# A change to a kernel

A Trainium2 kernel in raw Bass for eight cores. Each change is traced through the code before it is run; then its result is given, and at the end why.

## The inputs

From the reference program:

~~~python
D_MODEL = 2048
BATCH = 1
SEQ = 256
DEPTH = 1
MEM_LEN = 256
LRU_WIDTH = 2048
LRU_BLOCKS = 16
LRU_BLOCK_DIM = LRU_WIDTH // LRU_BLOCKS
CONV_WIDTH = 4
LRU_C = 8.0
DIFF_HEADS = 8
DIFF_HEAD_DIM = 128
DIFF_V_DIM = 2 * DIFF_HEAD_DIM
DIFF_QK_WIDTH = DIFF_HEADS * 2 * DIFF_HEAD_DIM
DIFF_WIDTH = DIFF_HEADS * DIFF_V_DIM
ROT_DIM = DIFF_HEAD_DIM // 4
ROPE_THETA = 500000.0
Q_BLOCK = 128
MEM_HEADS = 4
MEM_HEAD_DIM = 384
MEM_WIDTH = MEM_HEADS * MEM_HEAD_DIM
N_BRANCHES = 3
PEER_HEADS = 8
N_KEYS = 128
N_EXPERTS = N_KEYS * N_KEYS
PEER_TOPK = 16
PEER_KEY_DIM = 256
PEER_SUBKEY_DIM = PEER_KEY_DIM // 2
PEER_TOKEN_BLOCK = 128
DEEPNORM_ALPHA = (2 * DEPTH) ** 0.25
DEEPNORM_BETA = (8 * DEPTH) ** -0.25
LN_EPS = 1e-5
IN_SPLITS = (LRU_WIDTH, LRU_WIDTH, DIFF_QK_WIDTH, DIFF_QK_WIDTH, DIFF_WIDTH, MEM_WIDTH, N_BRANCHES * D_MODEL)
IN_WIDTH = sum(IN_SPLITS)
kernel_name = "hybrid_rglru_diffattn_memxattn_peer"
~~~

The reference program's inputs, by name, type and shape, before any split over the cores:

~~~text
x: float32 [1, 256, 2048]
mem: float32 [1, 256, 2048]
positions: int32 [1, 256]
w_in: float32 [1, 2048, 17920]
b_gate: float32 [1, 6144]
conv_w: float32 [1, 4, 2048]
conv_b: float32 [1, 2048]
lru_w_a: float32 [1, 2, 16, 128, 128]
lru_b_a: float32 [1, 2, 2048]
lru_w_i: float32 [1, 2, 16, 128, 128]
lru_b_i: float32 [1, 2, 2048]
lru_lambda: float32 [1, 2, 2048]
diff_lambda: float32 [1, 4, 128]
diff_subln: float32 [1, 256]
w_mem_kv: float32 [1, 2048, 3072]
w_branch_lru: float32 [1, 2048, 2048]
w_branch_diff: float32 [1, 2048, 2048]
w_branch_mem: float32 [1, 1536, 2048]
w_out: float32 [1, 2048, 2048]
ln1_g: float32 [1, 2048]
ln1_b: float32 [1, 2048]
peer_w_q: float32 [1, 2048, 2048]
peer_sub_keys: float32 [1, 8, 2, 128, 128]
peer_u: float32 [1, 16384, 2048]
peer_v: float32 [1, 16384, 2048]
ln2_g: float32 [1, 2048]
ln2_b: float32 [1, 2048]
~~~

## The kernel

This version passes the check below. Parts that the changes do not touch are left out, as marked.

~~~python
import math
from contextlib import ExitStack
import concourse.bass as bass
from concourse import mybir
f32, i32, u32 = mybir.dt.float32, mybir.dt.int32, mybir.dt.uint32
ALU = mybir.AluOpType
ACT = mybir.ActivationFunctionType
AX = mybir.AxisListType
P = 128
CORES = 8
D = 2048
TOK = 256
OWN = TOK // CORES
KT = D // P
KQ = 4
WIDE = 512
UNIT = KQ * WIDE
MEM = 256
MEM_HEADS, MEM_DIM = 4, 384
MEM_W = MEM_HEADS * MEM_DIM
MB = MEM_W // P
MC = MEM_DIM // P
HEADS, HD = 8, 128
VD = 2 * HD
HJ = 2 * HEADS
ROT, HALF_ROT, THETA = 32, 16, 500000.0
QSCALE, MSCALE = HD ** -0.5, MEM_DIM ** -0.5
LAM_INIT = 0.8 - 0.6 * math.exp(0.0)
ALPHA = 2.0 ** 0.25
EPS = 1e-5
PH, NK, TOPK = 8, 128, 16
HALF_H = PH // 2
REP = P // OWN
GATHERS = OWN * PH * TOPK // P
LOWEST = -3.0e38
COL_GATE, COL_AX, COL_Q, COL_K, COL_V, COL_MQ, COL_G = 0, 2048, 4096, 6144, 8192, 10240, 11776
V_CONV, V_CONVB, V_GATE, V_BA, V_LAM, V_SUB, V_LN, V_DL, V_OWN, V_ALL = 0, 64, 80, 128, 192, 224, 226, 290, 294, 302
PAIRS = 6
RAW = 2 * PAIRS
def groups_of(family, count, chunks=KQ, first=0):
    return [(family, g, j) for g in range(first, first + count) for j in range(chunks)]
# ... lines 42 to 54 left out
    order += [("out", g, j) for j in range(KQ) for g in range(4)] + groups_of("wq", 4)
    return order
ORDER = chunk_order()
NCH = len(ORDER)
AT = {c: m for m, c in enumerate(ORDER)}
BANK_N, BANK_S, BANK_W, BANK_T = (0, 1), (2, 3), (4, 5), (6, 7)
BANK_OUT = BANK_N + BANK_W
def chunk_width(m):
    return MC * WIDE if ORDER[m][0] == "mk" else KQ * MEM_DIM if ORDER[m][0] == "mv" else UNIT
AT_WORD = [0]
for _m in range(0, NCH, 2):
    AT_WORD.append(AT_WORD[-1] + chunk_width(_m) + chunk_width(_m + 1))
def result_groups():
    out, flip = [], 0
    for m, (fam, g, j) in enumerate(ORDER):
        if fam in ("ax", "k"):
            continue
        if fam == "v":
            if j == KQ - 1:
                out += [(fam, 2 * g + hh, m, BANK_N[hh], VD) for hh in range(2)]
                flip = 0
        elif fam == "out":
            if j == KQ - 1:
                out.append((fam, g, m, BANK_OUT[g], WIDE))
                flip = 0
        elif fam == "mk":
            out.append((fam, KQ * g + j, m, BANK_N[1], WIDE))
        elif fam == "q":
            if j == KQ - 1:
                out.append((fam, g, m, BANK_N[0], WIDE))
        elif j == (2 if fam == "mem" else KQ - 1):
            out.append((fam, g, m, BANK_N[flip], MEM_DIM if fam == "mv" else WIDE))
            flip ^= 1
    return out
GROUPS = result_groups()
GROUP_AT = {(fam, g): n for n, (fam, g, *_) in enumerate(GROUPS)}
ENDING = {}
for _n, _g in enumerate(GROUPS):
    ENDING.setdefault(_g[2], []).append(_n)
def before_on_bank(n):
    return max((k for k in range(n) if GROUPS[k][3] == GROUPS[n][3]), default=-1)
AX_AT = [AT["ax", i, 0] for i in range(KT)]
K_AT = [AT["k", i, 0] for i in range(KT)]
MK_END, MV_END, V_END = AT["mk", 3, 3], AT["mv", 3, 3], AT["v", 3, 3]
OUT_END, G_END, K_END = AT["out", 3, 3], AT["g", 11, 3], K_AT[-1]
LRU_DONE = AX_AT[-1] + 9
LAST = NCH + 6
MS = MK_END + 2
ME = MS + KT // 2
PM = ME + 4
DS = K_END + 4
XT = DS + 2
ON = V_END + 3
PICK, XR = (OUT_END + 8, NCH - 1), OUT_END + 9
SECOND, TURN = 2, 7
FIRST = TOPK // 2
CHOSEN = {0: 1, FIRST: 2, GATHERS // 2: 3}
LRU_LOAD = {AX_AT[2 * r] - 2 if r else 0: r for r in range(KT // 2)}
MEM_LOAD, KEY_LOAD = AX_AT[-1] + 10 + RAW, V_END + 1 + RAW
def late(n):
    fam, _, end, _, _ = GROUPS[n]
    if fam == "wq":
        return end, end, end
    if fam == "out":
        return end + 2, min(end + 2, OUT_END), min(end + 3, OUT_END + 2)
    return end + 2, end + 2, end + 3
EVAC, FOLD, TAKE = ({} for _ in range(3))
for _n in range(len(GROUPS)):
    for _table, _m in zip((EVAC, FOLD, TAKE), late(_n)):
        _table.setdefault(_m, []).append(_n)
def layer(nc, t_in, out):
    ctx = ExitStack()
    with ctx:
        def sb(name, shape, dt=f32, stack=ctx):
            return stack.enter_context(nc.sbuf_tensor(name, shape, dt))
        def sem(name):
            return ctx.enter_context(nc.semaphore(name))
        def overlaid(name, kb, *generations):
            made = []
            for gen in generations:
                with ExitStack() as st:
                    made.append([sb(n, s, d, st) for n, s, d in gen])
            sb(name, [P, kb * 256])
            return made
        raw_pair = [sb(f"raw{s}", [P, 2 * UNIT]) for s in range(PAIRS)]
        (xT,), (skT,) = overlaid(
            "held_x", 16,
            [("xT", [P, KT, TOK], f32)],
            [("skT", [P, HJ, NK], f32)])
        (kT,), (left, cand, cand2, hit, tv, ti, best, ci, cab, eb, pk, idx, gw, hdot, gl, smat, bst) = overlaid(
            "held_k", 16,
            [("kT", [P, HJ, TOK], f32)],
            [("left", [P, 2, NK], f32), ("cand", [P, TOPK * TOPK], f32),
             ("cand2", [P, TOPK * TOPK], f32), ("hit", [P, 2, TOPK, TOPK], f32), ("tv", [P, 2, TOPK], f32), ("ti", [P, 2, TOPK], u32),
             ("best", [P, TOPK], f32), ("ci", [P, TOPK], u32), ("cab", [P, 2, TOPK], u32),
             ("eb", [P, TOPK], f32), ("pk", [P, 2, TOPK], f32),
             ("idx", [P, GATHERS], u32), ("gw", [P, GATHERS], f32), ("hdot", [P, GATHERS], f32), ("gl", [P, GATHERS], f32),
             ("smat", [P, 2, OWN], f32), ("bst", [P, 4], f32)])
        (axp, xc, t_r, t_i, dec, dsq, lru_w), (rows_, padq, pmx), (ax, _, xrt), (qp, x1r, gr, br, yr, yn, lnT) = overlaid(
            "held_l", 32,
            [("axp", [P, 2, TOK + 4], f32), ("xc", [P, 2, 2, TOK], f32), ("t_r", [P, 2, 2, TOK], f32),
             ("t_i", [P, 2, 2, TOK], f32), ("dec", [P, 2, 2, TOK], f32), ("dsq", [P, 2, 2, TOK], f32),
             ("lru_w", [P, 2, 8 * P], f32)],
            [("rows_", [P, 2, D], f32), ("padq", [P, KT * P], f32), ("pmx", [P, KT, MEM_HEADS, OWN], f32)],
            [("ax", [P, KT, HEADS, OWN], f32), ("padq_held", [P, KT * P], f32), ("xrt", [P, 2, 2, 2 * P], f32)],
            [("qp", [P, HJ, OWN], f32), ("x1r", [P, WIDE], f32), ("gr", [P, WIDE], f32),
             ("br", [P, WIDE], f32), ("yr", [P, WIDE], f32), ("yn", [P, WIDE], f32), ("lnT", [P, 3, KQ, REP, OWN], f32)])
        hst, sel = t_r, dsq
        (rtmp, posi), (rsh, pm, pmT, mT), (_, ex, atT), (same_tok,) = overlaid(
            "held_c", 8,
            [("rtmp", [ROT, 4, TOK + OWN], f32), ("posi", [ROT, TOK + OWN], i32)],
            [("rsh", [ROT, WIDE], f32), ("pm", [P, MEM], f32), ("pmT", [P, 2, P], f32),
             ("mT", [P, 2, 2 * MEM], f32)],
            [("rsh_held", [ROT, WIDE], f32), ("ex", [P, 2, 2, TOK], f32), ("atT", [P, 2, TOK], f32)],
            [("same_tok", [P, P], f32)])
        vec = sb("vec", [P, V_ALL])
        ident, ones, fold = sb("ident", [P, P]), sb("ones", [P, P]), sb("fold", [P, OWN])
        iota16 = sb("iota16", [P, TOPK])
        sums, lnv = sb("sums", [P, 2]), sb("lnv", [P, 4])
        cosT, sinT = sb("cosT", [ROT, TOK + OWN]), sb("sinT", [ROT, TOK + OWN])
        ifr, ifc, sgn = sb("ifr", [1, ROT]), sb("ifc", [ROT, 1]), sb("sgn", [ROT, 1])
        hb, sp, nsp, spt = sb("hb", [P, 64]), sb("sp", [P, 32]), sb("nsp", [P, 32]), sb("spt", [P, 4, 32])
        lpd, lame, nlam, subs = sb("lpd", [P, 2]), sb("lame", [P, 2]), sb("nlam", [P, 1]), sb("subs", [P, 2])
        xoT = sb("xoT", [P, KT, OWN])
        aT, hown, qT = (sb(n, [P, KT, OWN]) for n in ("aT", "hown", "qT"))
        merged = sb("merged", [P, KT, OWN])
        gates = sb("gates", [P, 3 * KT, OWN])
        quarters_ = sb("quarters_", [P, 3, WIDE])
        mqT = sb("mqT", [P, MB, OWN])
        mt = sb("mt", [P, KQ, OWN])
        mx, nmx, zs, rz = (sb(n, [P, 6]) for n in ("mx", "nmx", "zs", "rz"))
        st32 = sb("st32", [P, HEADS, OWN])
        mean = sb("mean", [P, OWN])
        pre, cen, oT, x1, brm = aT, hown, qT, merged, mqT
        osq = ex[:, 0, :, :].rearrange("p j k -> p (j k)")
        ps = [ctx.enter_context(nc.psum_tensor(f"ps{b}", [P, 512], f32)) for b in range(4)]
        xrep = ctx.enter_context(nc.psum_tensor("ps4", [P, D], f32))
        ps += [xrep[:, b * WIDE:(b + 1) * WIDE] for b in range(4)]
        psS, psW, psT = ([ps[b] for b in bs] for bs in (BANK_S, BANK_W, BANK_T))
        raw_in = [sem(f"raw_in{s}") for s in range(PAIRS)]
        rows_in = [sem(f"rows_in{s}") for s in range(RAW)]
        pe_done = sem("pe_done")
        z_made, folded, taken, wide_read = sem("z_made"), sem("folded"), sem("taken"), sem("wide_read")
        consts, vec_in, xo_in, xall_in, pos_in = (sem(n) for n in ("consts", "vec_in", "xo_in", "xall_in", "pos_in"))
        set_pe, set_dve, set_act, trig = sem("set_pe"), sem("set_dve"), sem("set_act"), sem("trig")
        lru_in, xc_made, lru_mm, gates_read, expd, decays, squared, w_made, rooted, scanned, selected, summed = (
            sem("lru_" + n) for n in ("in", "xc", "mm", "gates_read", "gates_all", "decays", "squared", "w_made", "rooted",
                                      "scanned", "selected", "summed"))
        gelu_made, bra_made, sig_made = sem("gelu_made"), sem("bra_made"), sem("sig_made")
        memr_in, m_tr, mT_made, xt_tr, xt_made = (sem(n) for n in ("memr_in", "m_tr", "mT_made", "xt_tr", "xt_made"))
        m_score, m_max, m_exp, m_prob, m_turned, m_pT, pm_mm, pm_read = (
            sem("m_" + n) for n in ("score", "max", "exp", "prob", "turned", "pT", "pm", "pm_read"))
        pad_zero, q_padded, d_score, d_max, d_exp, d_attn, d_turned, d_atT, ax_mm, ax_read = (
            sem("d_" + n) for n in ("zero", "padded", "score", "max", "exp", "attn", "turned", "atT", "ax", "ax_read"))
        o_sq, o_sum, o_var, o_std, brd_made = (sem("o_" + n) for n in ("sq", "sum", "var", "std", "made"))
        ln_pre, ln_sum, ln_sq, ln_var, ln_std, x1_made, lnT_made, rows_turned, rows_made, y_mean = (
            sem("ln_" + n) for n in ("pre", "sum", "sq", "var", "std", "x1", "T_made", "rows_turned", "rows_made", "y_mean"))
        ranks, sk_in, xr_mm = (sem(n) for n in ("ranks", "sk_in", "xr_mm"))
        key_score, best_made, best_exp, idx_made = (sem(n) for n in ("key_score", "best_made", "best_exp", "idx_made"))
        dot_made, gelu_h, s_made, v_used, out_done = (
            sem(n) for n in ("dot_made", "gelu_h", "s_made", "v_used", "out_done"))
        dve_link = sem("dve_link")
        class Link:
            def __init__(self, eng, s):
                self.eng, self.sem, self.n = eng, s, 0
            def __call__(self, ins):
                ins.then_inc(self.sem, 1)
                self.n += 1
                self.eng.wait_ge(self.sem, self.n)
        def bc(ap, axis, shape):
            return ap.unsqueeze(axis).broadcast_to(shape)
        def rows_of(n):
            return OWN * (MC if GROUPS[n][0] == "mk" else KQ)
        def t_block(n):
            nb = GROUPS[n][4] // P
            return psT[n % 2][:, 0:nb * OWN].rearrange("p (b t) -> p b t", t=OWN)
        rows_order = [("u", 0)] + [r for n in range(GATHERS - 1) for r in (("u", n + 1), ("v", n))] + [("v", GATHERS - 1)]
        row_at = {r: NCH + k for k, r in enumerate(rows_order)}
        arrived = lambda m: (raw_in[m // 2 % PAIRS], 16 * (m // RAW + 1))
        def chunk(m):
            lo = chunk_width(m - 1) if m % 2 else 0
            return raw_pair[m // 2 % PAIRS][:, lo:lo + chunk_width(m)]
        def gathered_rows(m):
            return raw_pair[m // 2 % PAIRS][:, m % 2 * UNIT:(m % 2 + 1) * UNIT]
        gathered = lambda m: (rows_in[m % RAW], 16 * ((m - NCH) // RAW + 1))
        def load(eng, q):
            if q >= PAIRS:
                eng.wait_ge(pe_done, 2 * (q - PAIRS) + 2)
            w = AT_WORD[q + 1] - AT_WORD[q]
            src = t_in["stream"][P * AT_WORD[q]:P * AT_WORD[q + 1]].rearrange("(p c) -> p c", p=P)
            eng.dma_start(raw_pair[q % PAIRS][:, 0:w], src).then_inc(raw_in[q % PAIRS], 16)
        block = ctx.enter_context(nc.Block())
        @block.sync
        def _(sp_):
            sp_.dma_start(xoT[:, :, :], t_in["xoT"]).then_inc(xo_in, 16)
            for m in range(NCH):
                if m == 3:
                    sp_.dma_start(xT[:, :, :], t_in["xT"]).then_inc(xall_in, 16)
                if m in LRU_LOAD:
                    r = LRU_LOAD[m]
                    if r >= 2:
                        sp_.wait_ge(lru_mm, 2 * (r - 1))
                    sp_.dma_start(lru_w[:, r % 2, :], t_in["lru_w"][r]).then_inc(lru_in, 16)
                if m == MEM_LOAD:
                    sp_.wait_ge(summed, KT // 2)
                    sp_.dma_start(rows_[:, :, :].rearrange("p b d -> p (b d)"), t_in["memr"]).then_inc(memr_in, 16)
                if m == KEY_LOAD:
                    sp_.wait_ge(pe_done, V_END + 1)
                    sp_.dma_start(skT[:, :, :], t_in["skT"]).then_inc(sk_in, 16)
                if m % 4 == 1:
                    load(sp_, m // 2)
            sp_.wait_ge(x1_made, 2)
            sp_.dma_start(out, yn[:, :]).then_inc(out_done, 16)
            sp_.wait_ge(out_done, 16)
        @block.gpsimd
        def _(pool):
            for q in range(1, PAIRS, 2):
                load(pool, q)
            pool.memset(ident[:, :], 0.0).then_inc(consts, 1)
            pool.memset(ones[:, :], 1.0).then_inc(consts, 1)
            pool.memset(fold[:, :], 0.0).then_inc(consts, 1)
            pool.memset(axp[:, :, :], 0.0).then_inc(consts, 1)
            pool.memset(sgn[:, :], 1.0).then_inc(consts, 1)
            for j in range(HALF_ROT):
                pool.memset(ifr[0:1, j:ROT:HALF_ROT], float(THETA ** (-j / HALF_ROT))).then_inc(consts, 1)
            n = 5 + HALF_ROT
            pool.wait_ge(consts, n)
            pool.affine_select(out=ident[:, :], in_=ident[:, :], compare_op=ALU.not_equal, fill=1.0, base=0,
                               pattern=[[-1, P]], channel_multiplier=1).then_inc(consts, 1)
            pool.memset(sgn[0:HALF_ROT, :], -1.0).then_inc(consts, 1)
            for q in range(REP):
                pool.wait_ge(consts, n + 2 + q)
                pool.affine_select(out=fold[:, :], in_=fold[:, :], compare_op=ALU.not_equal, fill=1.0, base=-OWN * q,
                                   pattern=[[-1, OWN]], channel_multiplier=1).then_inc(consts, 1)
            def lru_square(r):
                pool.wait_ge(decays, r + 1)
                if r > 0:
                    pool.wait_ge(summed, r)
                pool.tensor_tensor(dsq[:, :, :, :], dec[:, :, :, :], dec[:, :, :, :], ALU.mult).then_inc(squared, 1)
            def lru_select(r):
                pool.wait_ge(scanned, r + 1)
                one_hot = vec[:, V_OWN:V_ALL].unsqueeze(1).unsqueeze(1).broadcast_to([P, 2, OWN, CORES])
                for b in range(2):
                    last = pool.tensor_tensor(sel[:, b, :, :].rearrange("p d (t c) -> p d t c", c=CORES),
                                              hst[:, b, :, :].rearrange("p d (c t) -> p d t c", c=CORES), one_hot, ALU.mult)
                last.then_inc(selected, 1)
            for m in range(NCH):
                if m % 4 == 1 and m > 1 and m // 2 + PAIRS - 1 < NCH // 2:
                    load(pool, m // 2 + PAIRS - 1)
                if m - 5 in AX_AT and AX_AT.index(m - 5) % 2 == 1:
                    lru_square(AX_AT.index(m - 5) // 2)
                if m - 8 in AX_AT and AX_AT.index(m - 8) % 2 == 1:
                    lru_select(AX_AT.index(m - 8) // 2)
                if m == ME + 1:
                    pool.wait_ge(m_score, KT // 2)
                    pool.memset(padq[:, :], 0.0).then_inc(pad_zero, 1)
            pool.iota(iota16[:, :], [[1, TOPK]], base=0, channel_multiplier=0,
                      allow_small_or_imprecise_dtypes=True).then_inc(ranks, 1)
            def free_slot(m):
                if m - RAW < NCH:
                    pool.wait_ge(pe_done, m - RAW + 1)
                else:
                    table, n = rows_order[m - RAW - NCH]
                    pool.wait_ge(dot_made if table == "u" else v_used, n + 1)
            for k, (table, n) in enumerate(rows_order):
                if table == "u" and n in CHOSEN:
                    pool.wait_ge(idx_made, CHOSEN[n])
                m = NCH + k
                free_slot(m)
                pool.indirect_dma_start(out=gathered_rows(m), out_offset=None, in_=t_in[table],
                                        in_offset=bass.IndirectOffsetOnAxis(ap=idx[:, n:n + 1], axis=0),
                                        ).then_inc(rows_in[m % RAW], 16)
        @block.scalar
        def _(act):
            act.dma_start(vec[:, :], t_in["vec"]).then_inc(vec_in, 16)
            act.dma_start(posi[:, :], t_in["pos"].partition_broadcast(ROT)).then_inc(pos_in, 16)
            def evacuate(n):
                fam, _, end, bank, cols = GROUPS[n]
                act.wait_ge(pe_done, end + 1)
                if n >= 3:
                    act.wait_ge(folded, n - 2)
                rows = rows_of(n)
                act.activation(quarters_[0:rows, n % 3, 0:cols], ps[bank][0:rows, 0:cols], ACT.Copy).then_inc(z_made, 1)
            def lru_gates(i):
                r, b = divmod(i, 2)
                act.wait_ge(lru_mm, i + 1)
                if b == 0 and r > 0:
                    act.wait_ge(selected, r)
                for d in range(2):
                    act.activation(t_i[:, b, d, :], psS[d][:, TOK:2 * TOK], ACT.Tanh,
                                   bias=hb[:, i + 32 + KT * d:i + 33 + KT * d], scale=0.5)
                    last = act.activation(t_r[:, b, d, :], psS[d][:, 0:TOK], ACT.Tanh,
                                          bias=hb[:, i + KT * d:i + 1 + KT * d], scale=0.5)
                last.then_inc(gates_read, 1)
            def lru_decays(r):
                act.wait_ge(gates_read, 2 * r + 2)
                if r > 0:
                    act.wait_ge(scanned, r)
                for b in range(2):
                    for d in range(2):
                        c = 2 * r + b + KT * d
                        last = act.activation(dec[:, b, d, :], t_r[:, b, d, :], ACT.Exp, bias=nsp[:, c:c + 1], scale=nsp[:, c:c + 1])
                last.then_inc(decays, 1)
                act.wait_ge(decays, r + 1)
                for b in range(2):
                    for d in range(2):
                        c = 2 * r + b + KT * d
                        last = act.activation(t_r[:, b, d, :], t_r[:, b, d, :], ACT.Tanh, bias=sp[:, c:c + 1], scale=sp[:, c:c + 1])
                last.then_inc(expd, 1)
            def lru_root(r):
                act.wait_ge(w_made, r + 1)
                act.activation(t_r[:, :, :, :], t_r[:, :, :, :], ACT.Sqrt).then_inc(rooted, 1)
            def gate_sigmoid(branch, n):
                act.wait_ge(taken, n + 1)
                g = gates[:, branch * KT:(branch + 1) * KT, :]
                act.activation(g, g, ACT.Sigmoid).then_inc(sig_made, 1)
            def weigh_best(half):
                act.wait_ge(best_made, half + 1)
                act.activation(eb[:, :], best[:, :], ACT.Exp, bias=bst[:, 0:1], accum_out=bst[:, 1:2]).then_inc(best_exp, 1)
            for m in range(LAST):
                if m == 0:
                    act.wait_ge(set_dve, 1)
                    act.activation(spt[:, 1, :], spt[:, 0, :], ACT.Exp, scale=-1.0).then_inc(set_act, 1)
                    act.wait_ge(set_pe, 1)
                    act.activation(lame[:, :], psS[0][:, 0:2], ACT.Exp).then_inc(set_act, 1)
                    act.activation(ifc[:, :], psS[1][0:ROT, 0:1], ACT.Copy).then_inc(set_act, 1)
                if m == 3:
                    act.wait_ge(trig, 1)
                    act.activation(sinT[:, :], rtmp[:, 2, :], ACT.Sin).then_inc(set_act, 1)
                    act.activation(cosT[:, :], rtmp[:, 3, :], ACT.Sin).then_inc(set_act, 1)
                for n in EVAC.get(m, []):
                    evacuate(n)
                if m - 4 in AX_AT:
                    i = AX_AT.index(m - 4)
                    lru_gates(i)
                    if i % 2 == 1:
                        lru_decays(i // 2)
                if m - 6 in AX_AT and AX_AT.index(m - 6) % 2 == 1:
                    lru_root(AX_AT.index(m - 6) // 2)
                if m == LRU_DONE:
                    gate_sigmoid(0, GROUP_AT["g", 3])
                    gate_sigmoid(1, GROUP_AT["g", 7])
                    act.activation(aT[:, :, :], aT[:, :, :], ACT.Gelu).then_inc(gelu_made, 1)
                if m == G_END + 4:
                    gate_sigmoid(2, GROUP_AT["g", 11])
                if MS <= m < ME:
                    t = m - MS
                    act.wait_ge(m_tr, t + 1)
                    if t >= 2:
                        act.wait_ge(m_score, t - 1)
                    act.activation(mT[:, t % 2, :], psS[1][:, :], ACT.Copy).then_inc(mT_made, 1)
                if m == ME + 2:
                    act.wait_ge(m_max, 1)
                    act.activation(pm[:, :], psS[0][:, 0:MEM], ACT.Exp, bias=nmx[:, 0:1], scale=MSCALE,
                                   accum_out=zs[:, 0:1]).then_inc(m_exp, 1)
                if m == ME + 3:
                    act.wait_ge(m_turned, 1)
                    act.activation(pmT[:, :, :].rearrange("p b c -> p (b c)"), psS[1][:, 0:2 * P], ACT.Copy).then_inc(m_pT, 1)
                if PM + 1 <= m <= PM + 4:
                    s = m - PM - 1
                    act.wait_ge(pm_mm, s + 1)
                    act.activation(pmx[:, KQ * s:KQ * s + KQ, :, :],
                                   psS[s % 2][:, :].rearrange("p (k h t) -> p k h t", k=KQ, t=OWN), ACT.Copy).then_inc(pm_read, 1)
                if m == DS + 2:
                    for half in range(2):
                        act.wait_ge(d_max, half + 1)
                        for j in range(2):
                            c = 2 * half + j
                            last = act.activation(ex[:, half, j, :], psS[half][:, j * TOK:(j + 1) * TOK], ACT.Exp,
                                                  bias=nmx[:, c + 1:c + 2], scale=QSCALE, accum_out=zs[:, c + 1:c + 2])
                        last.then_inc(d_exp, 1)
                if m == DS + 3:
                    act.wait_ge(d_turned, 1)
                    act.activation(atT[:, :, :].rearrange("p b c -> p (b c)"), psS[0][:, :], ACT.Copy).then_inc(d_atT, 1)
                if XT + 2 <= m <= XT + 9:
                    s = m - XT - 2
                    act.wait_ge(ax_mm, s + 1)
                    act.activation(ax[:, 2 * s:2 * s + 2, :, :],
                                   psS[s % 2][:, :].rearrange("p (k h t) -> p k h t", k=2, t=OWN), ACT.Copy).then_inc(ax_read, 1)
                if m == ON + 2:
                    act.wait_ge(o_var, 1)
                    act.activation(st32[:, :, :], st32[:, :, :], ACT.Sqrt).then_inc(o_std, 1)
                if m == OUT_END + 2:
                    act.wait_ge(ln_var, 1)
                    act.activation(mean[:, :], mean[:, :], ACT.Sqrt).then_inc(ln_std, 1)
                if m == PICK[0]:
                    weigh_best(0)
            for n in range(GATHERS):
                act.wait_ge(dot_made, n + 1)
                act.activation(gl[:, n:n + 1], hdot[:, n:n + 1], ACT.Gelu).then_inc(gelu_h, 1)
                if n == SECOND:
                    weigh_best(1)
                if n == TURN:
                    act.wait_ge(rows_turned, 1)
                    act.activation(gr[:, :], psS[0][:, :], ACT.Copy)
                    act.activation(br[:, :], psS[1][:, :], ACT.Copy)
                    act.activation(x1r[:, :], ps[BANK_N[1]][:, :], ACT.Copy, scale=ALPHA).then_inc(rows_made, 1)
            act.activation(lnv[:, 1:2], ones[:, 0:1], ACT.Sqrt)
            act.wait_ge(lnT_made, 5)
            act.wait_ge(y_mean, 1)
            act.activation(lnT[:, 0, :, :, :].rearrange("p b c t -> p (b c t)"), yr[:, :], ACT.Square, bias=lnv[:, 0:1],
                           accum_out=sums[:, 1:2]).then_inc(ln_sq, 1)
            act.wait_ge(ln_sum, 4)
            act.activation(lnv[:, 1:2], psS[1][:, 0:1], ACT.Sqrt, scale=1.0 / D, bias=lnv[:, 3:4]).then_inc(ln_std, 1)
        @block.vector
        def _(dve):
            link = Link(dve, dve_link)
            def setup_sums():
                dve.wait_ge(vec_in, 16)
                dve.tensor_scalar(hb[:, :], vec[:, V_BA:V_BA + 64], 0.5, None, ALU.mult)
                dve.tensor_tensor(lpd[:, :], vec[:, V_DL:V_DL + 4:2], vec[:, V_DL + 1:V_DL + 4:2], ALU.mult)
                dve.scalar_tensor_tensor(spt[:, 0, :], vec[:, V_LAM:V_LAM + 32], -1.0, vec[:, V_LAM:V_LAM + 32],
                                         ALU.mult, ALU.max).then_inc(set_dve, 1)
            def setup_softplus():
                dve.wait_ge(set_act, 3)
                s0, e_, r_, s2 = (spt[:, k, :] for k in range(4))
                link(dve.tensor_scalar(r_, e_, 2.0, None, ALU.add))
                link(dve.reciprocal(r_, r_))
                link(dve.tensor_tensor(r_, r_, e_, ALU.mult))
                link(dve.tensor_tensor(s2, r_, r_, ALU.mult))
                link(dve.tensor_scalar(s0, s2, 1.0 / 17, None, ALU.mult))
                for k in (15, 13, 11, 9, 7, 5, 3):
                    link(dve.scalar_tensor_tensor(s0, s0, 1.0 / k, s2, ALU.add, ALU.mult))
                link(dve.scalar_tensor_tensor(s0, s0, 1.0, r_, ALU.add, ALU.mult))
                link(dve.tensor_scalar(e_, vec[:, V_LAM:V_LAM + 32], -1.0, 0.0, ALU.mult, ALU.max))
                link(dve.scalar_tensor_tensor(s0, s0, 2.0, e_, ALU.mult, ALU.add))
                link(dve.tensor_scalar(sp[:, :], s0, 4.0, None, ALU.mult))
                link(dve.tensor_scalar(nsp[:, :], sp[:, :], -1.0, None, ALU.mult))
                link(dve.tensor_tensor(nlam[:, :], lame[:, 1:2], lame[:, 0:1], ALU.subtract))
                link(dve.tensor_scalar(nlam[:, :], nlam[:, :], -LAM_INIT, None, ALU.add))
                dve.tensor_scalar(subs[:, :], vec[:, V_SUB:V_SUB + 2], 1.0 - LAM_INIT, None, ALU.mult).then_inc(set_dve, 1)
            def setup_angles():
                dve.wait_ge(pos_in, 16)
                ang, turns, red, cang = (rtmp[:, k, :] for k in range(4))
                link(dve.tensor_copy(turns, posi[:, :]))
                link(dve.tensor_scalar(ang, turns, ifc[:, 0:1], None, ALU.mult))
                magic = 1.5 * 2.0 ** 23
                link(dve.tensor_scalar(turns, ang, 1.0 / (2 * math.pi), magic, ALU.mult, ALU.add))
                link(dve.tensor_scalar(turns, turns, -magic, None, ALU.add))
                c1 = 6.28125
                c2 = math.floor((2 * math.pi - c1) * 2.0 ** 20) / 2.0 ** 20
                c3 = 2 * math.pi - c1 - c2
                link(dve.scalar_tensor_tensor(red, turns, -c1, ang, ALU.mult, ALU.add))
                link(dve.scalar_tensor_tensor(red, turns, -c2, red, ALU.mult, ALU.add))
                link(dve.scalar_tensor_tensor(red, turns, -c3, red, ALU.mult, ALU.add))
                link(dve.tensor_scalar(red, red, 3.1415925, -3.1415925, ALU.min, ALU.max))
                link(dve.scalar_tensor_tensor(cang, red, -1.0, red, ALU.mult, ALU.min))
                dve.tensor_scalar(cang, cang, math.pi / 2, None, ALU.add).then_inc(trig, 1)
# ... lines 503 to 515 left out
            def lru_weight(r):
                dve.wait_ge(expd, r + 1)
                for b in range(2):
                    dve.scalar_tensor_tensor(t_i[:, b, :, :], t_i[:, b, :, :], 1.0,
                                             bc(xc[:, r % 2, b, :], 1, [P, 2, TOK]), ALU.add, ALU.mult)
                dve.wait_ge(squared, r + 1)
                link(dve.scalar_tensor_tensor(t_r[:, :, :, :], dsq[:, :, :, :], 1.0, t_r[:, :, :, :], ALU.add, ALU.mult))
                dve.sem_inc(w_made, 1)
            def lru_scan(r):
                dve.wait_ge(rooted, r + 1)
                link(dve.scalar_tensor_tensor(t_i[:, :, :, :], t_r[:, :, :, :], 0.5, t_i[:, :, :, :], ALU.mult, ALU.mult))
                for b in range(2):
                    dve.tensor_tensor_scan(hst[:, b, 0, :], dec[:, b, 0, :], t_i[:, b, 0, :], 0.0, ALU.mult, ALU.add)
                    last = dve.tensor_tensor_scan(hst[:, b, 1, ::-1], dec[:, b, 1, ::-1], t_i[:, b, 1, ::-1], 0.0, ALU.mult, ALU.add)
                last.then_inc(scanned, 1)
            def lru_own(r):
                dve.wait_ge(selected, r + 1)
                for b in range(2):
                    last = dve.tensor_reduce(hown[:, 2 * r + b, :], sel[:, b, :, :].rearrange("p d (t c) -> p t d c", c=CORES),
                                             AX.XY, ALU.add)
                last.then_inc(summed, 1)
            def rotary(rows4, blocks, width, lo_t):
                shuffled = rsh[:, 0:blocks * width].rearrange("p (b t) -> p b t", t=width)
                cs, sn = (bc(t[:, lo_t:lo_t + width], 1, [ROT, blocks, width]) for t in (cosT, sinT))
                link(dve.stream_shuffle(shuffled, rows4, [(k + HALF_ROT) % ROT for k in range(ROT)]))
                link(dve.tensor_tensor(shuffled, shuffled, sn, ALU.mult))
                link(dve.tensor_tensor(rows4, rows4, cs, ALU.mult))
                link(dve.tensor_tensor(rows4, rows4, shuffled, ALU.add))
            def take_keys(i):
                dve.wait_ge(pe_done, K_AT[i] + 1)
                if i == 0:
                    dve.wait_ge(set_dve, 3)
                dve.tensor_copy(kT[:, i, :], psW[i % 2][:, 0:TOK]).then_inc(wide_read, 1)
                dve.wait_ge(wide_read, KT + i + 1)
                rotary(kT[0:ROT, i:i + 1, :], 1, TOK, 0)
# ... lines 551 to 603 left out
            def top16(src, v, i, rest):
                link(dve.max(v[:, 0:8], src))
                link(dve.match_replace(rest, v[:, 0:8], src, LOWEST))
                link(dve.max(v[:, 8:16], rest))
                dve.max_index(i[:, 0:8], v[:, 0:8], src)
                link(dve.max_index(i[:, 8:16], v[:, 8:16], rest))
# ... lines 610 to 664 left out
            for m in range(LAST):
# ... lines 666 to 679 left out
                for lag, stage in ((5, lru_weight), (7, lru_scan), (8, lru_own)):
                    if m - lag in AX_AT and AX_AT.index(m - lag) % 2 == 1:
                        stage(AX_AT.index(m - lag) // 2)
                if m == LRU_DONE:
# ... lines 684 to 746 left out
            def second_norm_rows():
                for k in range(2):
                    of = vec[:, V_LN + (2 + k) * KT:V_LN + (3 + k) * KT].rearrange("p (c b) -> p b c", c=REP)
                    dve.tensor_copy(lnT[:, k, :, :, :], of.unsqueeze(3).broadcast_to([P, KQ, REP, OWN])).then_inc(lnT_made, 1)
                dve.tensor_copy(lnT[:, 2, :, :, :], x1[:, :, :].rearrange("p (c b) t -> p b c t", c=REP)).then_inc(lnT_made, 1)
                dve.memset(lnv[:, 3:4], EPS).then_inc(lnT_made, 1)
                dve.tensor_copy(same_tok[:, :].rearrange("p (c t) -> p c t", c=REP), bc(fold[:, :], 1, [P, REP, OWN])).then_inc(lnT_made, 1)
            def weigh(n):
                dve.wait_ge(gelu_h, n + 1)
                if n >= 2:
                    dve.wait_ge(v_used, n - 1)
                dve.tensor_scalar(smat[:, n % 2, :], fold[:, :], gl[:, n:n + 1], gw[:, n:n + 1], ALU.mult, ALU.mult).then_inc(s_made, 1)
# ... lines 759 to 781 left out
        def _(pe):
            def wide(m, w):
                if w >= 2:
                    pe.wait_ge(wide_read, w - 1)
                weights = chunk(m).rearrange("p (k c) -> p k c", c=P)
                for k in range(KT):
                    last = pe.matmul(psW[w % 2][:, 0:TOK], weights[:, k, :], xT[:, k, :], start=k == 0, stop=k == KT - 1)
                last.then_inc(pe_done, 1)
            def stationary(fam, g, j, k):
                if fam == "mk":
                    return mqT[:, MC * g + k, :]
                if fam == "mv":
                    return pmx[:, KQ * j + k, g, :]
                if fam == "v":
                    return ax[:, KQ * j + k, g, :]
                of = {"lru": aT, "mem": brm, "diff": oT, "out": merged, "wq": x1}
                return of.get(fam, xoT)[:, KQ * j + k, :]
            def narrow(m):
# ... lines 800 to 806 left out
                if first:
                    for e in ((n, n + 1) if fam == "v" else (n,)):
                        if before_on_bank(e) >= 0:
                            pe.wait_ge(z_made, before_on_bank(e) + 1)
                    if fam == "out" and g >= 2:
                        pe.wait_ge(wide_read, 2 * KT)
                parts = [(n + hh, slice(VD * hh, VD * (hh + 1)), 2 * g + hh) for hh in range(2)] if fam == "v" else [(n, slice(0, cols), g)]
# ... lines 814 to 818 left out
            def fold_turn(n):
                pe.wait_ge(z_made, n + 1)
                if n >= 2:
                    pe.wait_ge(taken, n - 1)
                nb = GROUPS[n][4] // P
                for b in range(nb):
                    last = pe.matmul(psT[n % 2][:, b * OWN:(b + 1) * OWN], quarters_[0:rows_of(n), n % 3, b * P:(b + 1) * P],
                                     fold[0:rows_of(n), :],
                                     start=True, stop=True)
                last.then_inc(folded, 1)
            def lru_products(i):
                r, b = divmod(i, 2)
                pe.wait_ge(xc_made, i + 1)
                pe.wait_ge(lru_in, 16 * (r + 1))
                if i > 0:
                    pe.wait_ge(gates_read, i)
# ... lines 835 to 841 left out
            def spread_tokens(s):
                for k in range(KQ * s, KQ * s + KQ):
                    for i in range(REP):
                        last = pe.matmul(xrep[OWN * i:OWN * (i + 1), k * P:(k + 1) * P], x1[:, k, :], ident[:, :], start=True, stop=True)
                last.then_inc(xr_mm, 1)
# ... lines 847 to 854 left out
            for m in range(LAST):
                if m < NCH:
                    fam, g, j = ORDER[m]
                    if ORDER[m] in ready:
# ... lines 859 to 965 left out
            def turn_rows():
                pe.wait_ge(idx_made, 3)
                pe.wait_ge(lnT_made, 5)
                for k, bank in enumerate((psS[0], psS[1], ps[BANK_N[1]])):
                    for b in range(KQ):
                        last = pe.transpose(bank[:, b * P:(b + 1) * P], lnT[:, k, b, :, :].rearrange("p c t -> p (c t)"), ident[:, :])
                last.then_inc(rows_turned, 1)
# ... lines 973 to 986 left out
def kernel(**inputs):
# ... lines 988 to 993 left out
    def blocks(w):
        return np.ascontiguousarray(w.reshape(KT, P, -1, P).transpose(2, 1, 0, 3)).reshape(-1, 1, P, UNIT)
    def quarters(w, cols=WIDE, blocks_=KQ):
        rows = w.shape[0] // P // blocks_
        v = w.reshape(rows, blocks_, P, w.shape[1] // cols, cols).transpose(3, 0, 2, 1, 4)
        return np.ascontiguousarray(v).reshape(-1, rows, P, blocks_ * cols)
    def turned(a):
        return np.ascontiguousarray(a.T.reshape(-1, P, a.shape[0]).transpose(1, 0, 2))
    def rows2(a):
        return np.ascontiguousarray(a.reshape(2, P, D).transpose(1, 0, 2)).reshape(P, 2 * D)
    def col(name):
        return np.asarray(inputs[name])[0].reshape(-1, P).T
# ... lines 1006 to 1023 left out
    stream = []
    for q in range(NCH // 2):
        pair = [weights["w_" + ORDER[m][0]][ORDER[m][1], ORDER[m][2]] for m in (2 * q, 2 * q + 1)]
        stream.append(np.concatenate(pair, axis=1).reshape(-1))
# ... lines 1028 to 1041 left out
    t_in = {name: nc.dram_tensor("in_" + name, a.shape, mybir.dt.from_np(a.dtype), kind="ExternalInput").ap() for name, a in maps[0].items()}
    maps = [{"in_" + name: a for name, a in core.items()} for core in maps]
    out = nc.dram_tensor("out_x", (P, WIDE), f32, kind="ExternalOutput").ap()
# ... lines 1045 to 1049 left out
~~~

## The check

Each version is built for the chip and then run in the instruction-level simulator with its race detector on. The run must end, and the outputs must be finite and agree with the reference within bounds. A version can fail by a data race, a semaphore race, a deadlock, NaN or inf, wrong values, a read of memory that it has not written, or a refusal by the build. The simulator fills memory that was never written with NaN and refuses most reads of bytes that still belong to an earlier tile.

## Change 1, to the kernel above

~~~diff
--- before.py
+++ after.py
@@ -252,6 +252,8 @@
                     sp_.dma_start(xT[:, :, :], t_in["xT"]).then_inc(xall_in, 16)
                 if m in LRU_LOAD:
                     r = LRU_LOAD[m]
+                    if r >= 1:
+                        sp_.wait_ge(lru_in, 16 * r)
                     if r >= 2:
                         sp_.wait_ge(lru_mm, 2 * (r - 1))
                     sp_.dma_start(lru_w[:, r % 2, :], t_in["lru_w"][r]).then_inc(lru_in, 16)
@@ -261,14 +263,12 @@
                 if m == KEY_LOAD:
                     sp_.wait_ge(pe_done, V_END + 1)
                     sp_.dma_start(skT[:, :, :], t_in["skT"]).then_inc(sk_in, 16)
-                if m % 4 == 1:
-                    load(sp_, m // 2)
             sp_.wait_ge(x1_made, 2)
             sp_.dma_start(out, yn[:, :]).then_inc(out_done, 16)
             sp_.wait_ge(out_done, 16)
         @block.gpsimd
         def _(pool):
-            for q in range(1, PAIRS, 2):
+            for q in range(PAIRS):
                 load(pool, q)
             pool.memset(ident[:, :], 0.0).then_inc(consts, 1)
             pool.memset(ones[:, :], 1.0).then_inc(consts, 1)
@@ -299,7 +299,7 @@
                                               hst[:, b, :, :].rearrange("p d (c t) -> p d t c", c=CORES), one_hot, ALU.mult)
                 last.then_inc(selected, 1)
             for m in range(NCH):
-                if m % 4 == 1 and m > 1 and m // 2 + PAIRS - 1 < NCH // 2:
+                if m % 2 == 1 and m > 1 and m // 2 + PAIRS - 1 < NCH // 2:
                     load(pool, m // 2 + PAIRS - 1)
                 if m - 5 in AX_AT and AX_AT.index(m - 5) % 2 == 1:
                     lru_square(AX_AT.index(m - 5) // 2)
~~~

### Trace

1. Hunks in order.
   - Sync LRU load: adds `wait_ge(lru_in, 16 * r)` for r>=1, before a write of `lru_w[:, r % 2, :]`.
   - Sync loop: removes `load(sp_, m // 2)` at m%4==1, meaning even q, raw_pair slots 0, 2, 4, and the `pe_done` waits inside it.
   - Pool prologue: `range(1, PAIRS, 2)` becomes `range(PAIRS)`, so q=0..5.
   - Pool loop: m%4==1 becomes m%2==1, loading q=m//2+5 into slot q%6 with raw_in[q%6].

2. Is every pair loaded exactly once? Before, sync at m=1, 5, 9 gave q=0, 2, 4, and pool gave 1, 3, 5, then m=5→7, m=9→9. After, the prologue gives 0..5, then m=3→6, m=5→7, m=7→8. The guard `m // 2 + PAIRS - 1 < NCH // 2` stops at q=NCH/2-1, reached at an odd m inside range(NCH). No pair is missing or doubled.

3. Is slot reuse ordered? Load q=6 writes slot 0 after `pe_done` >= 2, so chunks 0 and 1 are consumed. q=7 waits for 4, q=8 for 6. A middle q=20 waits for 30, and the last reader of slot 2 is q=14, chunks 28 and 29, count 30. Exact. PE reads after `arrived`: chunk 12 waits raw_in[0] >= 32. The second increment set is issued only after PE consumed chunks 0 and 1, which needed the first 16. Two DMAs never share one raw_in in flight, the hazard the Trainium skill's DMA page describes. All increments of each semaphore still come from one queue.

4. Can pool's new wait lock? At odd m it waits for `pe_done` >= 2*(m//2-1)+2 = m-1, so chunks 0..m-2. At m=3 that is chunks 0 and 1, loaded by q=0 in the prologue, and all that `consts` counts is issued before the loop. At m=5 it is 4, the same value as before. The m%4==3 turns have the same two-chunk slack as the old m%4==1 turns. Pool has by then issued stages up to m-1, including `lru_square` at AX+5 and `lru_select` at AX+8.

5. The reverse direction: do pool's blocking waits now starve PE of even pairs? `lru_square` at stage m waits for `decays`, made by ACT at AX+4=m-1. Pool has issued pairs through at least (m-1)//2+5, so chunks to about m+9. `lru_select` waits for `scanned`, a DVE stage at AX+7=m-1, with the same margin. At ME+1, `wait_ge(m_score, KT // 2)` needs PE score stages near ME, while chunks to about ME+10 are already issued. The lines of those PE stages are left out, but the transposes feeding them occupy MS to ME, so the margin is wide. ACT's `selected` wait at AX_AT[2r]+4 reaches pool stage AX_AT[2r-1]+8. The spacing lies in the unseen chunk_order, so no exact claim is made there; that wait pair existed already, and the new load before it needs only PE chunk m-2.

6. What did the removed sync waits protect? They held sync to PE's pace. LRU loads: r=0 fills slot 0, and r=1 fills slot 1, fresh bytes. r=2 rewrites slot 0 after `lru_mm` >= 2, the two products of r=0. r=7 waits for 12, the products through r=5. WAR is closed without `pe_done`.

7. Would `lru_in` become ambiguous once sync runs ahead? r=0 and r=1 could otherwise be in flight together, and could PE's `wait_ge(lru_in, 16)` then be met by mixed increments? The new wait closes this: r=1 issues at >=16, r=2 at >=32, r=7 at >=112. It waits only on DMAs already issued, so it cannot hang.

8. MEM_LOAD writes `rows_`, 16384 bytes of held_l: axp 2080, xc 4096, t_r 4096, t_i 4096 and the start of dec. `summed` >= 8 follows the last `selected` (pool read of hst), `scanned` (dec, t_i), `rooted` (t_r), `squared` (dec), and `lru_mm` through `gates_read` (xc). lru_w starts at 22560, outside. Ordering holds without the loads' waits.

9. KEY_LOAD puts skT over xT after `pe_done` >= V_END+1, its own wait, which follows the wide K matmuls in PE's in-order matmul stream. The xT DMA at m==3 writes fresh bytes, signalled by `xall_in`. The output DMA keeps `x1_made` >= 2.

10. Gathers: `free_slot` waits for `pe_done` >= m-RAW+1. The last even pairs were issued earlier on pool itself, and PE's consumption implies arrival. No operand changes: the same plain f32 copy already ran from pool for odd pairs. Six initial loads rather than three may queue more descriptors; each is a 128-row copy of long contiguous rows, so few descriptors.

11. Weighing: nothing found fails. The riskiest new access is the run-ahead LRU load of r=1 and later, closed by `sp_.wait_ge(lru_in, 16 * r)` with `lru_mm`. Even-pair reloads are closed by `eng.wait_ge(pe_done, 2 * (q - PAIRS) + 2)`. The residual risk is a hang through unseen stages now that pool feeds every pair. The forecast is a pass.

Verdict before the run: it passes the check (chance of passing: 88 in 100).

### Result

The version passed the check. It also gave the right result on a Trainium2 chip.

## Why change 1 passed

A near version failed with a semaphore race:

~~~text
SemaphoreRace: PE (I-2510) waits for semaphore $132 lru_in >= 32, which can be met by SP (I-55) (incremented it to 32) and also by SP (I-57) (incremented it to 48): on hardware the wait may pass after either.
~~~

From that version to this one:

~~~diff
--- before.py
+++ after.py
@@ -253,4 +253,6 @@
                 if m in LRU_LOAD:
                     r = LRU_LOAD[m]
+                    if r >= 1:
+                        sp_.wait_ge(lru_in, 16 * r)
                     if r >= 2:
                         sp_.wait_ge(lru_mm, 2 * (r - 1))
~~~

Dropping `load(sp_, m // 2)` from the sync loop takes out the waits on `pe_done` that slowed its queue. Its LRU loads can run ahead of PE. The place most easily broken is the count of `lru_in`, which each load raises by 16 and PE reads with `pe.wait_ge(lru_in, 16 * (r + 1))`.

Without the added line, the r=2 load waits only for `lru_mm` >= 2, the two products of r=0. The r=1 load may still be in flight, so PE's wait for 32 can be met with help from r=2's increments. The near version's message says this: `lru_in >= 32` can be met by I-55 (to 32) and I-57 (to 48), by their counts the r=1 and r=2 loads.

`sp_.wait_ge(lru_in, 16 * r)` issues r=2 only at 32, so one LRU load is in flight at a time. It cannot hang, since it waits for loads already issued. The rule is in the message, and the DMA page of the Trainium skill agrees: engines finish independently, and a later DMA's increments can fill an earlier count. `lru_mm` guards reuse of the two slots of `lru_w`, not the count.

In the earlier kernel the pair loads that sync issued behind each LRU load likely ordered this; `chunk_order` is left out. Pair reloads stay guarded by `eng.wait_ge(pe_done, 2 * (q - PAIRS) + 2)`.

The trace in hindsight. The forecast was right. Step 7 decided it: it saw that sync runs ahead, that increments could mix, and that the new wait closes this. Its example was r=0 with r=1 on the wait for 16; the message names the wait for 32, loads r=1 and r=2. Only the second was reported. Step 5 rested on left-out PE stages and on the spacing in `chunk_order`; the run ended, which settles its doubt about a hang now that pool feeds every pair. The correct result on the chip agrees.

To carry over. When waits leave a queue that also issues DMAs counted on one shared semaphore, look at that count again; it is safe if each such DMA waits for the previous one's full count, or is ordered after the wait that reads that count; a wait that guards buffer reuse two loads back does not do this.
